# A change to a kernel

A Trainium2 kernel in Tile for eight cores. Each change is traced through the code before it is run; then its result is given, and at the end why.

## The reference

~~~python
import jax, jax.numpy as jnp
from jax import lax
import numpy as np
D_MODEL = 2048
BATCH = 1
SEQ = 256
DEPTH = 1
PLE_DIM = 256
CONV_WIDTH = D_MODEL // 2
CONV_K = 3
HG_DK = 128
HG_DV = 128
HG_HEADS = (D_MODEL // 2) // HG_DV
CHUNK = 32
D_FF = ((8 * D_MODEL // 3 + 127) // 128) * 128
LN_EPS = 1e-5
RMS_EPS = 1e-6
ALPHA = (2.0 * DEPTH) ** 0.25
BETA = (8.0 * DEPTH) ** -0.25
MIX_SIZES = (CONV_WIDTH,) * 3 + (HG_HEADS * HG_DK,) * 2 + (HG_HEADS * HG_DV,) * 2 + (D_MODEL,) * 2
MIX_COLS = sum(MIX_SIZES)
kernel_name = "hybrid_conv_hgrn2_macaron_deepnorm"
def _split_points():
    return [int(s) for s in np.cumsum(MIX_SIZES)[:-1]]
def layer_norm(x, g, b):
    xf = x.astype(jnp.float32)
    mu = xf.mean(-1, keepdims=True)
    var = jnp.square(xf - mu).mean(-1, keepdims=True)
    y = (xf - mu) * lax.rsqrt(var + LN_EPS) * g.astype(jnp.float32) + b.astype(jnp.float32)
    return y.astype(x.dtype)
def swiglu(x, w_in, w_out):
    a, u = jnp.split(x @ w_in, 2, axis=-1)
    return (jax.nn.silu(a) * u) @ w_out
def causal_dwconv(u, w):
    return lax.conv_general_dilated(
        u, w[:, None, :].astype(u.dtype), window_strides=(1,), padding=[(CONV_K - 1, 0)],
        dimension_numbers=("NWC", "WIO", "NWC"), feature_group_count=u.shape[-1])
def short_conv_mixer(b_gate, c_gate, h, w_conv):
    return b_gate * causal_dwconv(c_gate * h, w_conv)
def chunked_gla(q, k, v, logf):
    bsz, s, h, dk = q.shape
    dv = v.shape[-1]
    n = s // CHUNK
    def to_chunks(t):
        return t.reshape(bsz, n, CHUNK, h, t.shape[-1]).transpose(1, 0, 3, 2, 4)
    qc, kc, vc, gc = to_chunks(q), to_chunks(k), to_chunks(v), to_chunks(logf)
    causal = jnp.tril(jnp.ones((CHUNK, CHUNK), dtype=bool))[:, :, None]
    def step(state, inp):
        qb, kb, vb, gb = inp
        cum = jnp.cumsum(gb, axis=2)
        o_inter = jnp.einsum('bhck,bhkv->bhcv', qb * jnp.exp(cum), state)
        diff = cum[:, :, :, None, :] - cum[:, :, None, :, :]
        decay = jnp.exp(jnp.where(causal, diff, -jnp.inf))
        scores = jnp.einsum('bhtk,bhsk,bhtsk->bhts', qb, kb, decay)
        o_intra = jnp.einsum('bhts,bhsv->bhtv', scores, vb)
        last = cum[:, :, -1:, :]
        new_state = (jnp.exp(last[:, :, 0, :])[..., None] * state
                     + jnp.einsum('bhsk,bhsv->bhkv', kb * jnp.exp(last - cum), vb))
        return new_state, o_inter + o_intra
    s0 = jnp.zeros((bsz, h, dk, dv), jnp.float32)
    _, o = lax.scan(step, s0, (qc, kc, vc, gc))
    return o.transpose(1, 0, 3, 2, 4).reshape(bsz, s, h, dv)
def hgrn2_mixer(q_raw, f_raw, i_in, g_raw, lower_bound, norm_w):
    bsz, s, _ = q_raw.shape
    f32 = jnp.float32
    q = jax.nn.silu(q_raw.astype(f32)).reshape(bsz, s, HG_HEADS, HG_DK)
    lb = lower_bound.reshape(HG_HEADS, HG_DK)
    f = lb + (1.0 - lb) * jax.nn.sigmoid(f_raw.astype(f32)).reshape(bsz, s, HG_HEADS, HG_DK)
    k = 1.0 - f
    v = i_in.astype(f32).reshape(bsz, s, HG_HEADS, HG_DV)
    o = chunked_gla(q, k, v, jnp.log(f))
    o = o * lax.rsqrt(jnp.mean(jnp.square(o), -1, keepdims=True) + RMS_EPS) * norm_w.astype(f32)
    o = o * jax.nn.silu(g_raw.astype(f32).reshape(bsz, s, HG_HEADS, HG_DV))
    return o.reshape(bsz, s, HG_HEADS * HG_DV).astype(q_raw.dtype)
def setup_float32(seed: int = 0) -> dict:
    key = jax.random.key(0)
    ks = jax.random.split(key, 18)
    nrm = lambda k, shape, scale: jax.random.normal(k, shape, jnp.float32) * scale
    L = DEPTH
    return {
        "x": nrm(ks[0], (BATCH, SEQ, D_MODEL), 1.0),
        "p": nrm(ks[1], (L, BATCH, SEQ, PLE_DIM), 1.0),
        "ln_g": 1.0 + nrm(ks[2], (L, 4, D_MODEL), 0.02),
        "ln_b": nrm(ks[3], (L, 4, D_MODEL), 0.02),
        "ffn1_w_in": nrm(ks[4], (L, D_MODEL, 2 * D_FF), D_MODEL ** -0.5),
        "ffn1_w_out": nrm(ks[5], (L, D_FF, D_MODEL), BETA * D_FF ** -0.5),
        "mix_w_in": nrm(ks[6], (L, D_MODEL, MIX_COLS), D_MODEL ** -0.5),
        "conv_w": nrm(ks[7], (L, CONV_K, CONV_WIDTH), CONV_K ** -0.5),
        "hg_lower_bound": nrm(ks[8], (L + 1, HG_HEADS * HG_DK), 0.1),
        "hg_norm_w": 1.0 + nrm(ks[9], (L, HG_DV), 0.02),
        "branch_w_conv": nrm(ks[10], (L, CONV_WIDTH, D_MODEL), BETA * CONV_WIDTH ** -0.5),
        "branch_w_hgrn": nrm(ks[11], (L, HG_HEADS * HG_DV, D_MODEL), BETA * (HG_HEADS * HG_DV) ** -0.5),
        "mix_w_out": nrm(ks[12], (L, D_MODEL, D_MODEL), BETA * D_MODEL ** -0.5),
        "ffn2_w_in": nrm(ks[13], (L, D_MODEL, 2 * D_FF), D_MODEL ** -0.5),
        "ffn2_w_out": nrm(ks[14], (L, D_FF, D_MODEL), BETA * D_FF ** -0.5),
        "ple_w_gate": nrm(ks[15], (L, D_MODEL, D_MODEL), D_MODEL ** -0.5),
        "ple_w_proj": nrm(ks[16], (L, PLE_DIM, D_MODEL), BETA * PLE_DIM ** -0.5),
    }
def reference_float32(x, p, ln_g, ln_b, ffn1_w_in, ffn1_w_out, mix_w_in, conv_w, hg_lower_bound,
              hg_norm_w, branch_w_conv, branch_w_hgrn, mix_w_out, ffn2_w_in, ffn2_w_out,
              ple_w_gate, ple_w_proj):
    lower_bounds = jnp.cumsum(jax.nn.softmax(hg_lower_bound.astype(jnp.float32), axis=0), axis=0)
    splits = _split_points()
    for i in range(DEPTH):
        x = layer_norm(ALPHA * x + 0.5 * swiglu(x, ffn1_w_in[i], ffn1_w_out[i]), ln_g[i, 0], ln_b[i, 0])
        z = x @ mix_w_in[i]
        b_gate, c_gate, h_conv, q_raw, f_raw, i_in, g_raw, gate_conv, gate_hgrn = jnp.split(z, splits, axis=-1)
        y_conv = short_conv_mixer(b_gate, c_gate, h_conv, conv_w[i])
        y_hgrn = hgrn2_mixer(q_raw, f_raw, i_in, g_raw, lower_bounds[i], hg_norm_w[i])
        merged = (jax.nn.sigmoid(gate_conv) * (y_conv @ branch_w_conv[i])
                  + jax.nn.sigmoid(gate_hgrn) * (y_hgrn @ branch_w_hgrn[i]))
        x = layer_norm(ALPHA * x + merged @ mix_w_out[i], ln_g[i, 1], ln_b[i, 1])
        x = layer_norm(ALPHA * x + 0.5 * swiglu(x, ffn2_w_in[i], ffn2_w_out[i]), ln_g[i, 2], ln_b[i, 2])
        ple = jax.nn.sigmoid(x @ ple_w_gate[i]) * (p[i] @ ple_w_proj[i])
        x = layer_norm(ALPHA * x + ple, ln_g[i, 3], ln_b[i, 3])
    return x
_drawn_inputs = setup_float32
def setup_float32(seed=0):
    import zlib
    import numpy as np
    out = dict(_drawn_inputs(seed))
    spreads = {}
    factors = {'hg_lower_bound': 8.0, 'hg_norm_w': 8.0}
    for name, (base, spread) in spreads.items():
        noise = np.random.default_rng([zlib.crc32(name.encode()), seed]).standard_normal(out[name].shape)
        drawn = base * np.exp(spread * noise) if base else spread * noise
        out[name] = __import__('jax').numpy.asarray(drawn.astype(out[name].dtype))
    for name, factor in factors.items():
        out[name] = (out[name] * factor).astype(out[name].dtype)
    return out
def setup_inputs():
    return {k: jnp.asarray(v).astype(jnp.bfloat16) for k, v in setup_float32(0).items()}
def reference(**inputs):
    out = reference_float32(**{k: v.astype(jnp.float32) for k, v in inputs.items()})
    return jax.tree.map(lambda v: v.astype(jnp.bfloat16), out)
~~~

## The kernel

This version passes the check below. Parts that the changes do not touch are left out, as marked.

~~~python
import numpy as np
import ml_dtypes
from concourse import mybir
import concourse.bass as bass
from concourse.kernels.custom_comms import mesh
S8 = ("core_a", "core_b", "hbm")
RG = [list(range(8))]
BF = mybir.dt.bfloat16
I32 = mybir.dt.int32
F32 = mybir.dt.float32
ACT = mybir.ActivationFunctionType
ALU = mybir.AluOpType
AX = mybir.AxisListType.X
ET = mybir.EngineType
ALPHA = 2.0 ** 0.25
LN_EPS = 1e-5
RMS_EPS = 1e-6
FF = 688
KT = [128, 128, 128, 128, 128, 48]
def input_shard_spec():
    return {
        "ffn1_w_out": (None, S8, None),
        "ffn2_w_out": (None, S8, None),
        "conv_w": (None, None, S8),
        "hg_lower_bound": (None, S8),
        "branch_w_conv": (None, None, S8),
        "branch_w_hgrn": (None, None, S8),
        "mix_w_out": (None, S8, None),
        "ple_w_gate": (None, None, S8),
        "ple_w_proj": (None, None, S8),
    }
def _levels():
    s = np.arange(128)[:, None]
    t = np.arange(128)[None, :]
    out = np.full((128, 128), -1.0, np.float32)
    for l in range(7):
        m = 64 >> l
        out[(s // (2 * m) == t // (2 * m)) & ((s // m) % 2 == 0) & ((t // m) % 2 == 1)] = l
    out[s == t] = 7
    return out
def kernel(tc, ins, outs):
    nc = tc.nc
    PE, V, A, G, SP = nc.tensor, nc.vector, nc.scalar, nc.gpsimd, nc.sync
# ... lines 44 to 50 left out
    with tc.sbuf_pool(name="wts", bufs=1) as wp, tc.sbuf_pool(name="acts", bufs=1) as ap, \
# ... lines 52 to 54 left out
        def bank(n, dt=F32):
            return pp.tile([128, 512 if dt == F32 else 1024], dt, name=f"bank{n}", tag=f"bank{n}")
        issued = []
        window = [1600000]
        def wload(out, in_, nbytes):
            i = SP.dma_start(out=out, in_=in_)
            acc = 0
            for prev, n in reversed(issued):
                acc += n
                if acc + nbytes > window[0]:
                    tc.add_manual_dep(i.ins, prev.ins.name, sync_dep, reason="load window")
                    break
            issued.append((i, nbytes))
        x_d = ins["x"][0]
        xraw = [ap.tile([128, 2048], BF, name=f"xraw{h}", tag=f"xraw{h}") for h in range(2)]
        for c in range(2):
            wload(xraw[0][:, c * 1024:(c + 1) * 1024], x_d[0:128, c * 1024:(c + 1) * 1024], 128 * 2048)
        ident = ap.tile([128, 128], BF, name="ident")
        A.dma_start(out=ident[:], in_=ident_d[:, :])
        onesr = ap.tile([128, 128], BF, name="onesr")
        V.memset(onesr[:], 1.0 / 128.0)
        wins = [wp.tile([128, 1408], BF, name=f"win{k}") for k in range(16)]
        for t in wins:
            V.memset(t[:, 1392:1408], 0.0)
        wtail = wp.tile([128, 2048], BF, name="wtail")
        V.memset(wtail[:], 0.0)
        hTs = [ap.tile([128, 6, 128], BF, name=f"hT{h}") for h in range(2)]
        for t in hTs:
            V.memset(t[64:128, 5, :], 0.0)
        masks = ap.tile([128, 8, 128], BF, name="masks")
        lev = wk.tile([128, 128], BF, name="lev", tag="SX")
        A.dma_start(out=lev[:], in_=levels_d[:, :])
        for l in range(8):
            G.tensor_scalar(masks[:, l, :], lev[:], float(l), None, op0=ALU.is_equal)
        raws = [ap.tile([64, 128], BF, name=f"raw_{key}") for key in ("ln_g", "ln_b")]
        craw = ap.tile([6, 128], BF, name="craw")
        praw = ap.tile([128, 2, 256], BF, name="praw")
        def load_small():
            for key, raw in zip(("ln_g", "ln_b"), raws):
                wload(raw[:], ins[key][0].rearrange("l (j p) -> (l j) p", p=128), 20000)
            wload(craw[0:3, :], ins["conv_w"][0], 10000)
            wload(craw[3:5, :], ins["hg_lower_bound"][:, :], 10000)
            wload(craw[5:6, :], ins["hg_norm_w"][:, :], 10000)
        def load_small2():
            wload(praw[:], ins["p"][0, 0].rearrange("(h t) c -> t h c", h=2), 128 * 1024)
        def load_ffn(n, otags, mid=None):
# ... lines 101 to 115 left out
            for k in range(6):
                t = wtail if k == 5 else wp.tile([128, 2048], BF, name=f"wout{n}_{k}", tag=otags[k])
# ... lines 118 to 124 left out
        def load_mix():
# ... lines 126 to 128 left out
            for nm, lo, hi in (("hg", 3, 7), ("cv", 0, 3), ("gt", 0, 2)):
                ts = []
                for k in range(16):
                    if k % 4 == 0:
                        c = 128 * (hi - lo) if nm != "gt" else 512
                        t = wp.tile([128, 4, c], BF, name=f"mix_{nm}{k // 4}", tag=f"mix_{nm}{k // 4}")
# ... lines 135 to 145 left out
        def load_rows(key, nk, cols, tag):
            per = 2048 // cols
            ts = []
            for i in range((nk + per - 1) // per):
                n = min(per, nk)
                t = wp.tile([128, n, cols], BF, name=f"w_{key}{i}", tag=tag[i])
                if n > 1:
                    for c in range(0, n, n // 2):
                        r0 = (i * per + c) * 128
                        wload(t[:, c:c + n // 2], ins[key][0, r0:r0 + n * 64, :].rearrange("(k p) n -> p k n", p=128), n * 64 * cols * 2)
                else:
                    for c in range(0, cols, cols // 2):
                        wload(t[:, 0, c:c + cols // 2], ins[key][0, i * 128:(i + 1) * 128, c:c + cols // 2], 64 * cols * 2)
                ts += [t[:, k, :] for k in range(n)]
            return ts
        def mm(dst, lhsT, rhs, start, stop):
            PE.matmul(dst, lhsT, rhs, start=start, stop=stop)
        def a2a(h, send, recv):
            mesh.tile_mesh_alltoall_device(tc, recv, send, replica_groups=RG, stream=f"s{h}")
        def allgather(h, dst, mine, pat="R p f -> S p R f"):
            mesh.tile_mesh_allgather_device(tc, dst, mine, pat, replica_groups=RG, stream=f"s{h}")
        def gather_many(stream, pairs, order=None):
            with tc.collective(replica_groups=RG, shared_outs=[d for d, _ in pairs], sems=len(pairs), stream=stream) as cc:
                incs = [cc.remote_dma_broadcast_einops(d, m, remote_sem=sem, repeat="R p f -> S p R f")
                        for (d, m), sem in zip(pairs, cc.sems)]
                for n in order or range(len(pairs)):
                    cc.wait_inc(cc.sems[n], incs[n], acquire=[pairs[n][0]])
        def ffn_k(h, banks, k, x, ms=range(11)):
            for m in ms:
                bk = banks[m // 4]
                mm(bk[:, (m % 4) * 128:(m % 4 + 1) * 128], wins[k][:, m * 128:(m + 1) * 128], x(k),
                   k == 0 and m % 4 == 0, k == 15 and m in (3, 7, 10))
        def ffn_end(h, banks, k0, x, hook=None):
            for ms in (range(0, 4), range(4, 8), range(8, 11)):
                for k in range(k0, 16):
                    ffn_k(h, banks, k, x, ms)
                if ms[0] == 0 and hook is not None:
                    hook()
        def ffn_act(h, banks, hook=None, early=False):
            hT = hTs[h]
            sa = w1.tile([128, 6, 128], F32, name="sa", tag="D")
            v3 = lambda t: t.rearrange("p (a b) -> p a b", b=128)
            A.activation(sa[:, 0:4, :].rearrange("p a b -> p (a b)"), banks[0][:], ACT.Silu)
            def first():
                V.tensor_mul(hT[0:64, 0:3, :], sa[0:64, 0:3, :], v3(banks[1][64:128, 128:512]))
                V.tensor_mul(hT[64:128, 0:2, :], sa[64:128, 0:2, :], v3(banks[1][0:64, 256:512]))
            if early:
                first()
            A.activation(sa[:, 4, :], banks[1][:, 0:128], ACT.Silu)
            A.activation(sa[0:64, 5, :], banks[1][0:64, 128:256], ACT.Silu)
            if not early:
                first()
            if hook is not None:
                hook()
            V.tensor_mul(hT[0:64, 3:6, :], sa[0:64, 3:6, :], v3(banks[2][64:128, 0:384]))
            V.tensor_mul(hT[64:128, 2:5, :], sa[64:128, 2:5, :], v3(banks[2][0:64, 0:384]))
        def down_q(h, q, send, lhs, rhs, nk, engs, bn, scale=None):
            b = bank(bn)
            for k in range(nk):
                for j in range(4):
                    mm(b[:, j * 128:(j + 1) * 128], lhs(k, q * 4 + j), rhs(k), k == 0 and j == 0, k == nk - 1 and j == 3)
            dst = send[:, :, q * 4:(q + 1) * 4, :].rearrange("p s j t -> p j s t")
            src = b[:].rearrange("p (j s t) -> p j s t", j=4, s=8)
            if engs[q] == "v":
                if scale is None:
                    V.tensor_copy(dst, src)
                else:
                    V.tensor_scalar(dst, src, scale, None, op0=ALU.mult)
            else:
                A.activation(dst, src, ACT.Copy, scale=1.0 if scale is None else scale)
        def ffn_down_q(h, q, send, w, engs, bn):
            down_q(h, q, send, lambda k, j: w[1][k][:, j * 128:(j + 1) * 128], lambda k: hTs[h][:, k, :], 6, engs, bn)
        def down_pairs(send, w, bns, hook=None):
            db = [bank(n) for n in bns]
            k01, k25 = (0, 1), (2, 3, 4, 5)
            for n, (q, ks) in enumerate(((0, k01), (1, k01), (2, k01), (3, k01), (0, k25), (1, k25), (2, k25), (3, k25))):
                for k in ks:
                    for j in range(4):
                        mm(db[q][:, j * 128:(j + 1) * 128], w[1][k][:, (q * 4 + j) * 128:(q * 4 + j + 1) * 128], hTs[1][:, k, :],
                           k == 0 and j == 0, k == 5 and j == 3)
                if n == 2 and hook is not None:
                    hook()
                if 5 in ks:
                    dst = send[:, :, q * 4:(q + 1) * 4, :].rearrange("p s j t -> p j s t")
                    src = db[q][:].rearrange("p (j s t) -> p j s t", j=4, s=8)
                    if q < 3:
                        A.copy(dst, src)
                    else:
                        V.tensor_copy(dst[:, 0:2], src[:, 0:2])
                        A.copy(dst[:, 2:4], src[:, 2:4])
        recvs = [ap.tile([128, 8, 256], BF, name=f"recv{h}") for h in range(2)]
        xalls = [ap.tile([128, 8, 256], BF, name=f"xall{h}") for h in range(2)]
        yalls = [ap.tile([128, 8, 256], BF, name=f"yall{h}", tag=f"yall{h}") for h in range(0)]
        def new_send():
            return wk.tile([128, 8, 16, 16], BF, name="send", tag="send")
        def rs(h, send):
            a2a(h, send[:].rearrange("p s j t -> p s (j t)"), recvs[h][:])
        def ln_sum(h, pe=None):
            if pe is not None:
                r0 = bank(pe)[:, 0:256]
                for r in range(8):
                    mm(r0, ident[:], recvs[h][:, r, :], r == 0, r == 7)
                return r0
            rv = recvs[h][:].rearrange("p r f -> p (r f)")
            r2 = w1.tile([128, 1024], BF, name="r2", tag="r2")
            V.tensor_add(r2[:], rv[:, 0:1024], rv[:, 1024:2048])
            r1 = w1.tile([128, 512], BF, name="r1", tag="SM")
            V.tensor_add(r1[:], r2[:, 0:512], r2[:, 512:1024])
            r0 = w1.tile([128, 256], F32, name="r0")
            V.tensor_add(r0[:], r1[:, 0:256], r1[:, 256:512])
            return r0[:]
        def ln_y(r0, scale, axh):
            y = wk.tile([128, 2, 256], F32, name="y")
            V.scalar_tensor_tensor(y[:, 0, :], r0, scale, axh[:].rearrange("p j t -> p (j t)"), op0=ALU.mult, op1=ALU.add)
            return y
        def ln_stats(h, y, act=False):
            st = wk.tile([128, 2, 16], F32, name="st")
            yr = y[:].rearrange("p a (j t) -> p a t j", j=16)
            if act:
                A.activation(y[:, 1, :], y[:, 0, :], ACT.Square)
                V.tensor_reduce(st[:, 0, :], yr[:, 0], op=ALU.add, axis=AX)
                V.tensor_reduce(st[:, 1, :], yr[:, 1], op=ALU.add, axis=AX)
            else:
                V.tensor_mul(y[:, 1, :], y[:, 0, :], y[:, 0, :])
                V.tensor_reduce(st[:], yr, op=ALU.add, axis=AX)
            return st
        def ln_mm(st, bn):
            b = bank(bn)
            PE.matmul(b[:, 0:32], onesd[:], st[:].rearrange("p a t -> p (a t)"), start=True, stop=True)
            return b
        bc = lambda v: v.unsqueeze(1).to_broadcast([128, 16, 16])
        bj = lambda v: v.unsqueeze(2).to_broadcast([128, 16, 16])
        def ln_head(y, b):
            s2 = wk.tile([128, 4, 16], F32, name="s2")
            mean, v_, r_, t_ = (s2[:, i, :] for i in range(4))
            V.tensor_copy(mean, b[:, 0:16])
            V.scalar_tensor_tensor(t_, b[:, 0:16], -1.0, mean, op0=ALU.mult, op1=ALU.mult)
            V.tensor_add(v_, b[:, 16:32], t_)
            A.activation(r_, v_, ACT.Abs_reciprocal_sqrt, bias=epsl[:])
            return mean, r_
        def ln_mid(y, mr, li):
            yn = wk.tile([128, 16, 16], F32, name="yn")
            V.tensor_sub(yn[:], y[:, 0, :].rearrange("p (j t) -> p j t", j=16), bc(mr[0]))
            V.tensor_mul(yn[:], yn[:], bj(lng[:, li, :]))
            return yn
        def ln_tail(yn, mr, li):
            V.tensor_mul(yn[:], yn[:], bc(mr[1]))
            yb = wk.tile([128, 16, 16], BF, name="yb")
            dst = yb[:].rearrange("p t j -> p j t") if li == 2 else yb[:]
            V.tensor_tensor(dst, yn[:], bj(lnb[:, li, :]), op=ALU.add)
            return yb
        def ln_apply(h, y, b, li):
            mr = ln_head(y, b)
            yn = ln_mid(y, mr, li)
            return ln_tail(yn, mr, li), yn
        def ln_resid(h, yn, li):
            a = ap.tile([128, 16, 16], F32, name=f"ax{li}_{h}", tag=f"axn{h}{li % 2}")
            V.scalar_tensor_tensor(a[:], yn[:], ALPHA, bj(lnba[:, li, :]), op0=ALU.mult, op1=ALU.add)
            return a
        def ln_finish(h, y, b, li):
            yb, yn = ln_apply(h, y, b, li)
            allgather(h, xalls[h][:], yb[:].rearrange("p j t -> p (j t)"))
            return ln_resid(h, yn, li) if li < 2 else None
        xf = [lambda j, h=h: xalls[h][:, :, j * 16:(j + 1) * 16] for h in range(2)]
        ffn1 = load_ffn(1, [f"wout{k}" for k in range(5)])
        def warm(n, bn):
            b = bank(bn)
            for _ in range(n):
                PE.matmul(b[:, 0:128], onesr[:], onesr[:], start=True, stop=True)
        warm(28, 5)
        xT = [ap.tile([128, 16, 128], BF, name=f"xT{h}", tag=f"yall{h}") for h in range(2)]
        def x_transpose(h):
            for q in range(2):
                b = bank(6 + q, BF)
                for j in range(8):
                    PE.transpose(b[:, j * 128:(j + 1) * 128], xraw[h][:, (q * 8 + j) * 128:(q * 8 + j + 1) * 128], ident[:])
                dst = xT[h][:, q * 8:(q + 1) * 8, :].rearrange("p a b -> p (a b)")
                (V.tensor_copy if q == 0 else A.copy)(dst, b[:])
# ... lines 324 to 326 left out
        sends = [new_send(), None]
        def down_ko(send, w, k, dbk):
            for j in range(16):
                mm(dbk[j // 4][:, (j % 4) * 128:(j % 4 + 1) * 128], w[1][k][:, j * 128:(j + 1) * 128], hTs[0][:, k, :],
                   k == 0 and j % 4 == 0, k == 5 and j % 4 == 3)
        BK = (2, 3, 5, 7, 9, 12, 14)
# ... lines 333 to 353 left out
        cst = ap.tile([128, 8], F32, name="cst")
        lng = ap.tile([128, 4, 16], F32, name="lng")
        lnb = ap.tile([128, 4, 16], F32, name="lnb")
        lnba = ap.tile([128, 4, 16], F32, name="lnba")
        lbt = ap.tile([128, 6], F32, name="lbt")
        normw = cst[:, 5:6]
        fA, fB, lbn = lbt[:, 2:3], lbt[:, 3:4], lbt[:, 4:5]
        epsr = ap.tile([128, 1], F32, name="epsr")
        V.memset(epsr[:], RMS_EPS)
        epsl = ap.tile([128, 1], F32, name="epsl")
        V.memset(epsl[:], LN_EPS)
        scr = ap.tile([128, 1], F32, name="scr")
        def act_set(fn):
            A.activation(scr[:], epsr[:], fn)
        SILU, RSQ = ACT.Silu, ACT.Abs_reciprocal_sqrt
        onesd = ap.tile([128, 128], F32, name="onesd")
        V.memset(onesd[:], 1.0 / 2048.0)
        axs = [ap.tile([128, 16, 16], F32, name=f"ax0_{h}", tag=f"axn{h}1") for h in range(2)]
# ... lines 372 to 393 left out
        def stats0():
            yy.append(ln_y(r0, 0.5, axs[0]))
            act_set(RSQ)
            yy.append(ln_stats(0, yy[0], act=True))
        ffn_act(1, bks[1], stats0)
        y0, st0 = yy
        sends[1] = new_send()
        ax1 = [None, None]
        def ln1():
            ax1[0] = ln_finish(0, y0, ln_mm(st0, 3), 0)
            act_set(SILU)
# ... lines 405 to 413 left out
        def load_emb(k):
            if k == 2:
                load_small2()
            else:
                wpj.extend(load_rows("ple_w_proj", 2, 256, ["mix_cv0"]))
        ffn2 = load_ffn(2, ["mix_hg0", "mix_hg1", "mix_hg2", "mix_hg3", "mix_gt0"], load_emb)
        wg = load_rows("ple_w_gate", 16, 256, ["mix_gt2", "mix_gt3"])
        class Half:
            pass
        HS = [Half(), Half()]
        def group(nm, h, k0, k1):
            n = 3 if nm == "cv" else 4
            o = HS[h]
            if k0 == 0:
                setattr(o, nm, bank({"hg": (0, 0), "cv": (1, 7), "gt": (6, 6)}[nm][h]))
            bk = getattr(o, nm)
            for k in range(k0, k1):
                for m in range(n):
                    mm(bk[:, m * 128:(m + 1) * 128], mixw[nm][k][:, m * 128:(m + 1) * 128], xf[h](k),
                       k == 0 and m == 0, k == 15 and m == n - 1)
        def gla_act(h):
            o, b0 = HS[h], HS[h].hg
            o.suf = w1.tile([128, 128], F32, name="suf")
            o.pre = w1.tile([128, 128], F32, name="pre")
            V.memset(o.suf[:], 1.0)
            th = w1.tile([128, 128], F32, name="th")
            o.kq = wk.tile([128, 2, 128], BF, name="kq")
# ... lines 441 to 444 left out
            o.vT = w1.tile([128, 128], BF, name="vT")
            A.copy(o.vT[:], b0[:, 256:384])
            o.sg = wk.tile([128, 128], F32, name="sg")
            A.activation(o.sg[:], b0[:, 384:512], ACT.Silu)
        def gla_levels(h, lo, hi):
            o = HS[h]
            if lo == 0:
                o.KD = wk.tile([128, 6, 128], BF, name="KD")
                o.QD = wk.tile([128, 7, 128], BF, name="QD")
                V.tensor_mul(o.QD[:, 0, :], o.pre[:], o.kq[:, 1, :])
            for l in range(lo, hi):
                m = 1 << l
                sv = o.suf[:].rearrange("p (n w) -> p n w", w=2 * m)
                pv = o.pre[:].rearrange("p (n w) -> p n w", w=2 * m)
                bcd = [128, 64 // m, m]
                if l < 6 or h == 0:
                    V.tensor_mul(sv[:, :, 0:m], sv[:, :, 0:m], pv[:, :, 2 * m - 1:2 * m].to_broadcast(bcd))
                if l < 6 or h == 1:
                    V.tensor_mul(pv[:, :, m:2 * m], pv[:, :, m:2 * m], pv[:, :, m - 1:m].to_broadcast(bcd))
                if l < 6:
                    V.tensor_mul(o.KD[:, l, :], o.suf[:], o.kq[:, 0, :])
                    V.tensor_mul(o.QD[:, l + 1, :], o.pre[:], o.kq[:, 1, :])
                else:
                    o.x = ap.tile([128, 128], BF, name=f"kx{h}")
                    V.tensor_mul(o.x[:], (o.suf, o.pre)[h][:], o.kq[:, h, :])
        def gla_v(h):
            o = HS[h]
            tb = bank((7, 0)[h], BF)
            PE.transpose(tb[:, 0:128], o.vT[:], ident[:])
            o.v = ap.tile([128, 128], BF, name=f"v{h}")
            A.copy(o.v[:], tb[:, 0:128])
        def gla_scores(h):
            o = HS[h]
            s0, s1 = bank((3, 5)[h]), bank((4, 0)[h])
            o.SM = w1.tile([128, 8, 128], BF, name="SM", tag="D")
            for l in range(8):
                sb = s0 if l < 4 else s1
                kk = o.kq[:, 0, :] if l in (6, 7) else o.KD[:, 5 - l, :]
                qq = o.kq[:, 1, :] if l == 7 else o.QD[:, 6 - l, :]
                mm(sb[:, (l % 4) * 128:(l % 4 + 1) * 128], kk, qq, True, True)
            if h == 1:
                o.ob = bank(1)
                mm(o.ob[:, 128:256], HS[0].x[:], o.x[:], True, True)
            for c, sb in ((0, s0), (1, s1)):
                sl = slice(c * 4, c * 4 + 4)
                V.tensor_mul(o.SM[:, sl, :].rearrange("p a b -> p (a b)"), sb[:], masks[:, sl, :].rearrange("p a b -> p (a b)"))
            if h == 1:
                o.SX = wk.tile([128, 128], BF, name="SX")
                A.copy(o.SX[:], o.ob[:, 128:256])
        def gla_out(h):
            o = HS[h]
            if h == 0:
                o.ob = bank(5)
            for l in range(8):
                mm(o.ob[:, 0:128], o.v[:], o.SM[:, l, :], l == 0, l == 7 and h == 0)
            if h == 1:
                mm(o.ob[:, 0:128], HS[0].v[:], o.SX[:], False, True)
            o.o2 = wk.tile([128, 128], BF, name="o2")
            A.activation(o.o2[:], o.ob[:, 0:128], ACT.Square)
            o.on = w1.tile([128, 128], F32, name="on")
            V.scalar_tensor_tensor(o.on[:], o.ob[:, 0:128], normw, o.sg[:], op0=ALU.mult, op1=ALU.mult)
        def gla_norm(h):
            o = HS[h]
            mm(o.ob[:, 256:384], onesr[:], o.o2[:], True, True)
            rs_ = w1.tile([128, 128], F32, name="rs")
            A.activation(rs_[:], o.ob[:, 256:384], ACT.Abs_reciprocal_sqrt, bias=epsr[:])
            V.tensor_mul(o.ysend[:, 1, :], o.on[:], rs_[:])
            o.yall = ap.tile([128, 8, 256], BF, name="yall", tag=f"yall{h}")
            allgather(h, o.yall[:], o.ysend[:].rearrange("p a b -> p (a b)"))
        def conv(h):
            o, b1 = HS[h], HS[h].cv
            o.ysend = wk.tile([128, 2, 128], BF, name="ysend")
            cc = w1.tile([128, 384], F32, name="cc", tag="r2")
            A.copy(cc[:], b1[:, 0:384])
            o.u = ap.tile([128, 130], F32, name=f"u{h}")
            if h == 0:
                G.memset(o.u[:, 0:2], 0.0)
            else:
                G.tensor_copy(o.u[:, 0:2], HS[0].u[:, 128:130])
            G.tensor_mul(o.u[:, 2:130], cc[:, 128:256], cc[:, 256:384])
            o.cc = cc
        def conv_taps(h):
            o, cc = HS[h], HS[h].cc
            cvt = w1.tile([128, 3, 128], F32, name="cvt", tag="SM")
            for i in range(3):
                A.activation(cvt[:, i, :], o.u[:, i:i + 128], ACT.Copy, scale=cst[:, i:i + 1])
            G.tensor_add(cvt[:, 0, :], cvt[:, 0, :], cvt[:, 1, :])
            G.tensor_add(cvt[:, 0, :], cvt[:, 0, :], cvt[:, 2, :])
            G.tensor_mul(o.ysend[:, 0, :], cvt[:, 0, :], cc[:, 0:128])
        def gates(h):
            o = HS[h]
            o.tg = wk.tile([128, 4, 128], F32, name="tg")
            A.activation(o.tg[:].rearrange("p a b -> p (a b)"), o.gt[:], ACT.Tanh, scale=0.5)
        def branch_mm(h, g):
            o = HS[h]
            bb = bank((2, (5, 0)[h])[g])
            wt = (bwc, bwh)[g]
            for jj in range(2):
                for r in range(8):
                    mm(bb[:, jj * 128:(jj + 1) * 128], wt[r][:, jj * 128:(jj + 1) * 128],
                       o.yall[:, r, g * 128:(g + 1) * 128], r == 0, r == 7)
            if g == 0:
                o.mg2 = w1.tile([128, 512], F32, name="mg2", tag="SM")
            sl = slice(g * 256, g * 256 + 256)
            V.scalar_tensor_tensor(o.mg2[:, sl], o.tg[:].rearrange("p a b -> p (a b)")[:, sl], 1.0, bb[:, 0:256], op0=ALU.add, op1=ALU.mult)
        def branch_end(h):
            o = HS[h]
            o.mg = wk.tile([128, 2, 128], BF, name="mg")
            V.tensor_add(o.mg[:].rearrange("p a b -> p (a b)"), o.mg2[:, 0:256], o.mg2[:, 256:512])
        def mixout(h, engs):
            o = HS[h]
            send = new_send()
            for q in range(4):
                down_q(h, q, send, lambda k, j: wmo[k][:, j * 128:(j + 1) * 128], lambda k: o.mg[:, k, :], 2, engs,
                       ((1, 3, 4, 2), (0, 5, 4, 1))[h][q], 0.5)
            rs(h, send)
        group("hg", 0, 0, 16)
        r1 = ln_sum(1, pe=2)
        gla_act(0)
        act_set(RSQ)
        y1 = ln_y(r1, 0.5, axs[1])
        st1 = ln_stats(1, y1)
        group("cv", 0, 0, 8)
        b1 = ln_mm(st1, 7)
        mr1 = ln_head(y1, b1)
        yn1 = ln_mid(y1, mr1, 0)
        yb1 = ln_tail(yn1, mr1, 0)
        allgather(1, xalls[1][:], yb1[:].rearrange("p j t -> p (j t)"))
        gla_levels(0, 0, 7)
        group("cv", 0, 8, 16)
        gla_v(0)
        conv(0)
        conv_taps(0)
        warm(16, 3)
        group("hg", 1, 0, 10)
        gla_scores(0)
        group("hg", 1, 10, 16)
        gla_out(0)
        group("gt", 0, 0, 3)
        gla_norm(0)
        act_set(SILU)
        gla_act(1)
        ax1[1] = ln_resid(1, yn1, 0)
        group("gt", 0, 3, 16)
        gla_v(1)
        gates(0)
        act_set(RSQ)
        gla_levels(1, 0, 3)
        branch_mm(0, 0)
        branch_mm(0, 1)
        branch_end(0)
        gla_levels(1, 3, 6)
        group("cv", 1, 0, 5)
        mixout(0, "aaaa")
        gla_levels(1, 6, 7)
        group("cv", 1, 5, 12)
        gla_scores(1)
        group("cv", 1, 12, 16)
        conv(1)
        group("gt", 1, 0, 1)
        gla_out(1)
        conv_taps(1)
        y0 = ln_y(ln_sum(0, pe=3), 1.0, ax1[0])
        st0 = ln_stats(0, y0, act=True)
        gla_norm(1)
        group("gt", 1, 1, 4)
        pT = ap.tile([128, 2, 2, 128], BF, name="pT")
        bp = bank(1, BF)
        for hh in range(2):
            for c in range(2):
                PE.transpose(bp[:, (hh * 2 + c) * 128:(hh * 2 + c + 1) * 128], praw[:, hh, c * 128:(c + 1) * 128], ident[:])
        A.copy(pT[:].rearrange("p a b c -> p (a b c)"), bp[:, 0:512])
        group("gt", 1, 4, 6)
        ax2 = [None, None]
        ax2[0] = ln_finish(0, y0, ln_mm(st0, 4), 1)
        group("gt", 1, 6, 16)
        act_set(SILU)
        gates(1)
        act_set(RSQ)
        branch_mm(1, 0)
        branch_mm(1, 1)
        branch_end(1)
        pjs = []
        for h in range(2):
            b = bank((7, 3)[h])
            for c in range(2):
                mm(b[:, 0:256], pT[:, h, c, :], wpj[c], c == 0, c == 1)
            pj = wk.tile([128, 256], F32, name="pj")
            V.tensor_scalar(pj[:], b[:, 0:256], 0.5, None, op0=ALU.mult)
            pjs.append(pj)
        fb = ((7, 6, 3), (0, 4, 5))
        bks = [[bank(n) for n in fb[0]], None]
        mixout(1, "aaaa")
        for k in range(5):
            ffn_k(0, bks[0], k, xf[0])
        y1 = ln_y(ln_sum(1), 1.0, ax1[1])
        st1 = ln_stats(1, y1)
        for k in range(5, 9):
            ffn_k(0, bks[0], k, xf[0])
        ax2[1] = ln_finish(1, y1, ln_mm(st1, 2), 1)
        act_set(SILU)
        for k in range(9, 12):
            ffn_k(0, bks[0], k, xf[0])
        ffn_end(0, bks[0], 12, xf[0])
        ffn_act(0, bks[0])
        bks[1] = [bank(n) for n in fb[1]]
        wgs = []
        for i in range(2):
            t = wp.tile([128, 8, 256], BF, name=f"wgs{i}", tag=f"wout{i}")
            for k in range(8):
                wgs.append(t[:, k, :])
        sends = [new_send(), None]
        for k in range(5):
            ffn_k(1, bks[1], k, xf[1])
        dbk = [bank(n) for n in (1, 2, 7, 6)]
        kb = 5
        for k, n in enumerate((0, 0, 0, 0, 0, 0)):
            down_ko(sends[0], ffn2, k, dbk)
            for _ in range(n):
                ffn_k(1, bks[1], kb, xf[1])
                kb += 1
        for q in range(4):
            dst = sends[0][:, :, q * 4:(q + 1) * 4, :].rearrange("p s j t -> p j s t")
            (V.tensor_copy if q % 2 == 0 else A.copy)(dst, dbk[q][:].rearrange("p (j s t) -> p j s t", j=4, s=8))
        rs(0, sends[0])
        ax3 = [None, None]
        for j in range(16):
            A.activation(wgs[j], wg[j], ACT.Copy, scale=lng[:, 2, j:j + 1])
        lgb = wk.tile([128, 16, 33], BF, name="lgb", tag="QD")
        G.memset(lgb[:], 0.0)
        G.tensor_copy(lgb[:, :, 0], lng[:, 2, :])
        G.tensor_copy(lgb[:, :, 32], lnb[:, 2, :])
        y0 = ln_y(ln_sum(0), 0.5, ax2[0])
        st0 = ln_stats(0, y0, act=True)
        while kb < 9:
            ffn_k(1, bks[1], kb, xf[1])
            kb += 1
        ffn_end(1, bks[1], 9, xf[1])
        ffn_act(1, bks[1], early=True)
        act_set(RSQ)
        ax3[0] = ln_finish(0, y0, ln_mm(st0, 3), 2)
        act_set(SILU)
        out = outs[0][0]
        x3 = [xalls[h][:].rearrange("p r f -> p (r f)").rearrange("p (n j) -> p n j", j=16) for h in range(2)]
        fgb = ap.tile([128, 2, 256], BF, name="fgb")
        crow2 = wk.tile([33, 256], BF, name="crow2", tag="tg")
        G.memset(crow2[:], 0.0)
        for i, key in enumerate(("ln_g", "ln_b")):
            wload(fgb[:, i, :], ins[key][0, 3:4, bass.ds(pid * 256, 256)].to_broadcast([128, 256]), 128 * 512)
            wload(crow2[i * 32:i * 32 + 1, :], ins[key][0, 2:3, bass.ds(pid * 256, 256)], 512)
        gown = wk.tile([128, 2], F32, name="gown")
        V.tensor_copy(gown[:], lng[:, 2, bass.ds(pidv * 2, 2)])
        gd = wk.tile([128, 2, 128], BF, name="gd", tag="QD")
        for c in range(2):
            V.tensor_scalar(gd[:, c, :], ident[:], gown[:, c:c + 1], None, op0=ALU.mult)
        def own_cols(h):
            xr = wk.tile([128, 2, 128], BF, name="xr")
            V.tensor_copy(xr[:], x3[h][:, :, bass.ds(pidv * 2, 2)].rearrange("p n j -> p j n"))
            return xr
        def ple(h, xr):
            bs = (bank(3), bank(4))
            b2 = bank(5, BF)
            tp = w1.tile([128, 256], F32, name="tp", tag="SM")
            y = wk.tile([128, 2, 256], F32, name="y")
            fs = wk.tile([128, 2, 2], F32, name="fs")
            for c in range(2):
                PE.transpose(b2[:, c * 128:(c + 1) * 128], xr[:, c, :], ident[:])
            for c in range(2):
                sl = slice(c * 128, (c + 1) * 128)
                for j in range(16):
                    mm(bs[c][:, 0:128], x3[h][:, :, j], wg[j][:, sl], j == 0, j == 15)
                A.activation(tp[:, sl], bs[c][:, 0:128], ACT.Tanh, scale=0.5)
                if c == 1:
                    act_set(RSQ)
                V.scalar_tensor_tensor(tp[:, sl], tp[:, sl], 1.0, pjs[h][:, sl], op0=ALU.add, op1=ALU.mult)
                V.scalar_tensor_tensor(y[:, 0, sl], b2[:, sl], ALPHA, tp[:, sl], op0=ALU.mult, op1=ALU.add, accum_out=fs[:, c, 0:1])
                A.activation(y[:, 1, sl], y[:, 0, sl], ACT.Square, accum_out=fs[:, c, 1:2])
            return y, fs
        def ple_folded(h, rw, xr, out0):
            bs = (bank(7), bank(1))
            b2 = bank(2)
            tp = w1.tile([128, 256], F32, name="tp", tag="SM")
            y = wk.tile([128, 2, 256], F32, name="y")
            fs = wk.tile([128, 2, 2], F32, name="fs")
            col = wk.tile([128, 2], F32, name="col")
            dg = w1.tile([128, 8, 16], F32, name="dg", tag="D")
            srv = sr[:].rearrange("p r (a t) -> p a r t", a=3)
            V.tensor_copy(rw[:], srv[0:33, 2])
            V.scalar_tensor_tensor(dg[:], srv[:, 1], 0.5, ident[:].rearrange("p (r t) -> p r t", r=8),
                                   op0=ALU.mult, op1=ALU.mult, accum_out=col[:, 0:1])
            V.tensor_scalar(col[:, 1:2], col[:, 0:1], 2.0 * ALPHA, None, op0=ALU.mult)
            rwv = rw[:].rearrange("p r t -> p (r t)")
            for c in range(2):
                sl = slice(c * 128, (c + 1) * 128)
                for j in range(16):
                    mm(bs[c][:, 0:128], x3[h][:, :, j], wgs[j][:, sl], j == 0, False)
                if c == 0:
                    for d in range(2):
                        mm(b2[:, d * 128:(d + 1) * 128], xr[:, d, :], gd[:, d, :], d == 0, False)
            for c in range(2):
                sl = slice(c * 128, (c + 1) * 128)
                mm(bs[c][:, 0:128], rwv, crow[:, sl], False, True)
                A.activation(tp[:, sl], bs[c][:, 0:128], ACT.Tanh, scale=col[:, 0:1])
            mm(b2[:, 0:256], rwv, crow2[:], False, True)
            for c in range(2):
                sl = slice(c * 128, (c + 1) * 128)
                V.scalar_tensor_tensor(tp[:, sl], tp[:, sl], 1.0, pjs[h][:, sl], op0=ALU.add, op1=ALU.mult)
                V.scalar_tensor_tensor(y[:, 0, sl], b2[:, sl], col[:, 1:2], tp[:, sl], op0=ALU.mult, op1=ALU.add, accum_out=fs[:, c, 0:1])
                if c == 0:
                    A.activation(y[:, 1, sl], y[:, 0, sl], ACT.Square, accum_out=fs[:, c, 1:2])
                else:
                    last = V.scalar_tensor_tensor(y[:, 1, sl], y[:, 0, sl], 1.0, y[:, 0, sl], op0=ALU.mult, op1=ALU.mult, accum_out=fs[:, c, 1:2])
            gather_many("s1", [out0, (frv[h], fs[:].rearrange("p c a -> p (c a)"))], (1, 0))
            return y, last
        def final_stats(fr):
            s8 = wk.tile([128, 8], F32, name="s8")
            sm, m, q, v, r = s8[:, 0:2], s8[:, 2:3], s8[:, 3:4], s8[:, 4:5], s8[:, 5:6]
            V.tensor_reduce(sm, fr[:].rearrange("p n a -> p a n"), op=ALU.add, axis=AX)
            V.scalar_tensor_tensor(q, s8[:, 0:1], -1.0, s8[:, 0:1], op0=ALU.mult, op1=ALU.mult)
            V.tensor_scalar(m, s8[:, 0:1], 1.0 / 2048.0, None, op0=ALU.mult)
            V.scalar_tensor_tensor(v, s8[:, 1:2], 2048.0, q, op0=ALU.mult, op1=ALU.add)
            A.activation(r, v, ACT.Abs_reciprocal_sqrt, scale=1.0 / 2048.0 ** 2, bias=epsl[:])
            return m, r
        falls = [None, None]
        def final(h, y, mr, pool=False):
            m, r = mr
            fo = wk.tile([128, 256], BF, name="fo")
            if pool:
                G.tensor_scalar(y[:, 1, :], y[:, 0, :], m, r, op0=ALU.subtract, op1=ALU.mult)
                G.tensor_mul(y[:, 1, :], y[:, 1, :], fgb[:, 0, :])
                G.tensor_add(fo[:], y[:, 1, :], fgb[:, 1, :])
            else:
                V.scalar_tensor_tensor(y[:, 1, :], y[:, 0, :], m, fgb[:, 0, :], op0=ALU.subtract, op1=ALU.mult)
                V.scalar_tensor_tensor(fo[:], y[:, 1, :], r, fgb[:, 1, :], op0=ALU.mult, op1=ALU.add)
            fall = ap.tile([128, 2048], BF, name=f"fall{h}", tag=f"xraw{h}")
            falls[h] = fall
            fv = fall[:].rearrange("p (r f) -> p r f", r=8)
            if h == 0:
                return fv, fo[:]
            gather_many("s1", [(fv[g * 32:(g + 1) * 32], fo[g * 32:(g + 1) * 32, :]) for g in range(4)])
        def store(h, after=None):
            i = SP.dma_start(out=out[h * 128:(h + 1) * 128, :], in_=falls[h][:])
            if after is not None:
                tc.add_manual_dep(i.ins, after.ins.name, sync_dep, reason="small gather first")
        sends[1] = new_send()
        xr0 = own_cols(0)
        down_pairs(sends[1], ffn2, (7, 6, 1, 2))
        rs(1, sends[1])
        fr = [ap.tile([128, 16, 2], F32, name=f"fr{h}") for h in range(2)]
        frv = [f[:].rearrange("p (r c) a -> p r (c a)", r=8) for f in fr]
        sr = wk.tile([128, 8, 48], F32, name="sr", tag="KD")
        tail = [xalls[1][:], frv[0], sr[:]]
        incs = [0] * len(tail)
        cc = None
        def send_one(n, mine):
            incs[n] = cc.remote_dma_broadcast_einops(tail[n], mine, remote_sem=cc.sems[n], repeat="R p f -> S p R f")
        def recv_one(n):
            cc.wait_inc(cc.sems[n], incs[n], acquire=[tail[n]])
        def last_sum():
            r0 = bank(0)[:, 0:256]
            for r in range(6):
                mm(r0, ident[:], recvs[1][:, r, :], r == 0, r == 5)
            axr = wk.tile([128, 256], F32, name="axr", tag="yn")
            V.tensor_add(axr[:], recvs[1][:, 6, :], recvs[1][:, 7, :])
            V.scalar_tensor_tensor(axr[:], axr[:], 0.5, ax2[1][:].rearrange("p j t -> p (j t)"), op0=ALU.mult, op1=ALU.add)
            y16 = wk.tile([128, 16, 16], BF, name="yb")
            V.scalar_tensor_tensor(y16[:].rearrange("p t j -> p j t"), r0.rearrange("p (j t) -> p j t", j=16), 0.5, axr[:].rearrange("p (j t) -> p j t", j=16),
                                   op0=ALU.mult, op1=ALU.add)
            send_one(0, y16[:].rearrange("p t j -> p (t j)"))
            recv_one(0)
            sq = wk.tile([128, 16, 16], F32, name="sq", tag="yn")
            A.activation(sq[:], y16[:], ACT.Square)
            st = wk.tile([128, 2, 16], F32, name="st")
            V.tensor_reduce(st[:, 0, :], y16[:], op=ALU.add, axis=AX)
            V.tensor_reduce(st[:, 1, :], sq[:], op=ALU.add, axis=AX)
            return st
        f0 = ple(0, xr0)
        block = tc.collective(replica_groups=RG, shared_outs=tail, sems=3, stream="s1")
# ... lines 823 to 826 left out
        for j in range(12):
            mm(cb[0:33, 0:256], lgb[:, j, :], wg[j], j == 0, False)
        b1 = ln_mm(st1, 3)
        for j in range(12, 16):
            mm(cb[0:33, 0:256], lgb[:, j, :], wg[j], False, j == 15)
        crow = wk.tile([33, 256], BF, name="crow", tag="kq")
        rw = wk.tile([33, 8, 16], BF, name="rw", tag="kq")
        ns = wk.tile([128, 3, 16], F32, name="ns")
        nt = wk.tile([128, 2, 16], F32, name="nt")
        A.activation(nt[:, 0, :], b1[:, 0:16], ACT.Square)
        V.tensor_scalar(ns[:, 0, :], b1[:, 0:16], -1.0, None, op0=ALU.mult)
        V.tensor_scalar(ns[:, 2, :], b1[:, 0:16], -1.0, None, op0=ALU.mult)
        V.scalar_tensor_tensor(nt[:, 1, :], b1[:, 16:32], LN_EPS, nt[:, 0, :], op0=ALU.add, op1=ALU.subtract)
        A.activation(ns[:, 1, :], nt[:, 1, :], ACT.Abs_reciprocal_sqrt)
        V.scalar_tensor_tensor(ns[32:33, 2, :], nt[32:33, 1, :], 0.0, ns[32:33, 1, :], op0=ALU.max, op1=ALU.mult)
# ... lines 842 to 847 left out
        m0 = final_stats(fr[0])
        act_set(SILU)
        out0 = final(0, f0[0], m0)
        f1 = ple_folded(1, rw, xr1, out0)
        act_set(RSQ)
        store(0, f1[1])
        final(1, f1[0], final_stats(fr[1]))
# ... lines 855 to 857 left out
~~~

## The check

Each version is built for the chip and then run in the instruction-level simulator with its race detector on. The run must end, and the outputs must be finite and agree with the reference within bounds. A version can fail by a data race, a semaphore race, a deadlock, NaN or inf, wrong values, a read of memory that it has not written, or a refusal by the build. The simulator fills memory that was never written with NaN and refuses most reads of bytes that still belong to an earlier tile. Tile gives a tile its slot at its first write; tiles of one tag take their slots in the order in which the code first writes them, while other ready work may be reordered; a deadlock over slots is found when the kernel is built. The race detector takes semaphore waits and drains, with what follows from them, as order. Queue order serves between TensorE's matmuls and transposes, except in the row-tile case below; on another engine it does not order a compute instruction's write after an earlier compute instruction's read, whatever the distance. It also counts as data races, when nothing orders them, two engines on one PSUM bank and 32-partition quadrant, reads included; two matmuls from different row tiles of one tiling mode into one bank and quadrant; and two Pool instructions in which different Q7 cores both read or both write the same 16 partitions, the cores being counted from each operand's start partition. A wait on an engine's compute instruction covers its earlier compute instructions. Most reads of SBUF or PSUM bytes last written under another tensor's name are refused, padding included.

## Change 1, to the kernel above

~~~diff
--- before.py
+++ after.py
@@ -215,7 +215,7 @@
                 A.activation(dst, src, ACT.Copy, scale=1.0 if scale is None else scale)
         def ffn_down_q(h, q, send, w, engs, bn):
             down_q(h, q, send, lambda k, j: w[1][k][:, j * 128:(j + 1) * 128], lambda k: hTs[h][:, k, :], 6, engs, bn)
-        def down_pairs(send, w, bns, hook=None):
+        def down_pairs(send, w, bns, hook=None, hk=2):
             db = [bank(n) for n in bns]
             k01, k25 = (0, 1), (2, 3, 4, 5)
             for n, (q, ks) in enumerate(((0, k01), (1, k01), (2, k01), (3, k01), (0, k25), (1, k25), (2, k25), (3, k25))):
@@ -223,7 +223,7 @@
                     for j in range(4):
                         mm(db[q][:, j * 128:(j + 1) * 128], w[1][k][:, (q * 4 + j) * 128:(q * 4 + j + 1) * 128], hTs[1][:, k, :],
                            k == 0 and j == 0, k == 5 and j == 3)
-                if n == 2 and hook is not None:
+                if n == hk and hook is not None:
                     hook()
                 if 5 in ks:
                     dst = send[:, :, q * 4:(q + 1) * 4, :].rearrange("p s j t -> p j s t")
@@ -545,12 +545,17 @@
                        o.yall[:, r, g * 128:(g + 1) * 128], r == 0, r == 7)
             if g == 0:
                 o.mg2 = w1.tile([128, 512], F32, name="mg2", tag="SM")
-            sl = slice(g * 256, g * 256 + 256)
-            V.scalar_tensor_tensor(o.mg2[:, sl], o.tg[:].rearrange("p a b -> p (a b)")[:, sl], 1.0, bb[:, 0:256], op0=ALU.add, op1=ALU.mult)
-        def branch_end(h):
-            o = HS[h]
-            o.mg = wk.tile([128, 2, 128], BF, name="mg")
-            V.tensor_add(o.mg[:].rearrange("p a b -> p (a b)"), o.mg2[:, 0:256], o.mg2[:, 256:512])
+                o.mg = wk.tile([128, 2, 128], BF, name="mg")
+            tv = o.tg[:].rearrange("p a b -> p (a b)")
+            if g == 0:
+                V.scalar_tensor_tensor(o.mg2[:, 0:256], tv[:, 0:256], 1.0, bb[:, 0:256], op0=ALU.add, op1=ALU.mult)
+                return
+            for jj in range(2):
+                lo = slice(jj * 128, jj * 128 + 128)
+                sl = slice(256 + jj * 128, 384 + jj * 128)
+                V.scalar_tensor_tensor(o.mg2[:, sl], tv[:, sl], 1.0, bb[:, lo], op0=ALU.add, op1=ALU.mult)
+            for jj in range(2):
+                V.tensor_add(o.mg[:, jj, :], o.mg2[:, jj * 128:jj * 128 + 128], o.mg2[:, 256 + jj * 128:384 + jj * 128])
         def mixout(h, engs):
             o = HS[h]
             send = new_send()
@@ -592,7 +597,6 @@
         gla_levels(1, 0, 3)
         branch_mm(0, 0)
         branch_mm(0, 1)
-        branch_end(0)
         gla_levels(1, 3, 6)
         group("cv", 1, 0, 5)
         mixout(0, "aaaa")
@@ -608,22 +612,22 @@
         st0 = ln_stats(0, y0, act=True)
         gla_norm(1)
         group("gt", 1, 1, 4)
+        group("gt", 1, 4, 7)
+        ax2 = [None, None]
+        ax2[0] = ln_finish(0, y0, ln_mm(st0, 4), 1)
+        group("gt", 1, 7, 10)
         pT = ap.tile([128, 2, 2, 128], BF, name="pT")
         bp = bank(1, BF)
         for hh in range(2):
             for c in range(2):
                 PE.transpose(bp[:, (hh * 2 + c) * 128:(hh * 2 + c + 1) * 128], praw[:, hh, c * 128:(c + 1) * 128], ident[:])
         A.copy(pT[:].rearrange("p a b c -> p (a b c)"), bp[:, 0:512])
-        group("gt", 1, 4, 6)
-        ax2 = [None, None]
-        ax2[0] = ln_finish(0, y0, ln_mm(st0, 4), 1)
-        group("gt", 1, 6, 16)
+        group("gt", 1, 10, 16)
         act_set(SILU)
         gates(1)
         act_set(RSQ)
         branch_mm(1, 0)
         branch_mm(1, 1)
-        branch_end(1)
         pjs = []
         for h in range(2):
             b = bank((7, 3)[h])
@@ -668,7 +672,7 @@
             (V.tensor_copy if q % 2 == 0 else A.copy)(dst, dbk[q][:].rearrange("p (j s t) -> p j s t", j=4, s=8))
         rs(0, sends[0])
         ax3 = [None, None]
-        for j in range(16):
+        for j in range(10):
             A.activation(wgs[j], wg[j], ACT.Copy, scale=lng[:, 2, j:j + 1])
         lgb = wk.tile([128, 16, 33], BF, name="lgb", tag="QD")
         G.memset(lgb[:], 0.0)
@@ -682,8 +686,14 @@
         ffn_end(1, bks[1], 9, xf[1])
         ffn_act(1, bks[1], early=True)
         act_set(RSQ)
-        ax3[0] = ln_finish(0, y0, ln_mm(st0, 3), 2)
-        act_set(SILU)
+        def ln3():
+            ax3[0] = ln_finish(0, y0, ln_mm(st0, 3), 2)
+            act_set(SILU)
+            for j in range(10, 16):
+                if j < 13:
+                    A.activation(wgs[j], wg[j], ACT.Copy, scale=lng[:, 2, j:j + 1])
+                else:
+                    V.tensor_scalar(wgs[j], wg[j], lng[:, 2, j:j + 1], None, op0=ALU.mult)
         out = outs[0][0]
         x3 = [xalls[h][:].rearrange("p r f -> p (r f)").rearrange("p (n j) -> p n j", j=16) for h in range(2)]
         fgb = ap.tile([128, 2, 256], BF, name="fgb")
@@ -788,7 +798,7 @@
                 tc.add_manual_dep(i.ins, after.ins.name, sync_dep, reason="small gather first")
         sends[1] = new_send()
         xr0 = own_cols(0)
-        down_pairs(sends[1], ffn2, (7, 6, 1, 2))
+        down_pairs(sends[1], ffn2, (7, 6, 1, 2), ln3, 0)
         rs(1, sends[1])
         fr = [ap.tile([128, 16, 2], F32, name=f"fr{h}") for h in range(2)]
         frv = [f[:].rearrange("p (r c) a -> p r (c a)", r=8) for f in fr]
~~~

### Trace

**Step 1. The hunks.**
- `down_pairs` gains `hk=2`, and the hook fires at `n == hk`. This touches banks 7, 6, 1, 2 only through the caller.
- `branch_mm` absorbs `branch_end`: `o.mg` is allocated at g == 0, the g == 1 product is split into two 128-column pieces, and two adds follow. Touched: bank 2, banks 5/0, tags "SM" and `mg`.
- The call `branch_end(0)` is removed.
- The `pT` block (bank 1) moves behind `ln_finish(0, ..., 1)`. The "gt" slices become 1-4, 4-7, 7-10, 10-16, and `branch_end(1)` is removed.
- The `wgs` scaling loop shrinks to j = 0..9.
- `ln_finish(0, y0, ln_mm(st0, 3), 2)`, `act_set(SILU)` and scaling j = 10..15 move into `ln3()`. Touched: bank 3, `xalls[0]`, stream s0, tiles `wgs0`/`wgs1`.
- `down_pairs(sends[1], ffn2, (7, 6, 1, 2), ln3, 0)` now calls it.

**Step 2. Does the split in `branch_mm` cover the same elements?** At g = 0, `mg2[:, 0:256]` = (tg[0:256] + 1) * bb[0:256]. At g = 1, jj = 0: `lo` is 0:128 and `sl` is 256:384. At jj = 1: `lo` is 128:256 and `sl` is 384:512. The adds give mg[:, 0] = mg2[0:128] + mg2[256:384] and mg[:, 1] = mg2[128:256] + mg2[384:512], which is the old sum. Each product has one PSUM operand (`bb`), and the adds read only SBUF, so the operands are legal on VectorE.

Every byte of `mg` is written before `mixout` reads `o.mg[:, k, :]` for k = 0, 1. Its first write still comes after both products, where `branch_end` wrote it, with nothing else traced between, so its place among first writes stands. Both `branch_end` call sites go with the function, so no stale name is left.

**Step 3. Do the "gt" slices for half 1 still add up?** `group("gt", 1, 0, 1)` allocates bank 6 with k0 == 0. The later calls run k = 1..3, 4..6, 7..9, 10..15. The start flag falls only at k = 0, m = 0, and the stop at k = 15, m = 3. All sixteen k appear once. They read `xf[1]`, that is `xalls[1]`. The interposed `ln_finish(0, ..., 1)` gathers into `xalls[0]`, a different tile.

**Step 4. Does the moved `pT` block meet a bank still in use?** Bank 1 holds `HS[1].ob`, whose last reader is the activation on `o.ob[:, 256:384]` in `gla_norm(1)`, traced before both the old and the new position. The next user is `mixout(1)`, which takes banks (0, 5, 4, 1) and comes later. `ln_mm(st0, 4)` uses bank 4. `pT` is read in the `pjs` loop, still after `A.copy(pT...)`. `praw` is loaded earlier, by `load_small2` through `load_emb`; the call site inside `load_ffn` is partly left out, but the move only makes the read later.

**Step 5. Are all sixteen `wgs` slices written before their reader?** j = 0..9 are written in the loop, so `wgs1` gets its first write at j = 8. j = 10, 11, 12 are written by ScalarE and 13, 14, 15 by VectorE inside `ln3`. The VectorE form has an SBUF tensor and a [128, 1] fp32 pointer scalar, both starting at partition 0. The reader is `wgs[j][:, sl]` in `ple_folded`, called far below. `lgb` and `cb` use `wg`, not `wgs`. This closes.

**Step 6. What does the hook at n = 0 do to the PSUM groups of `down_pairs`?** At n = 0, q = 0 and ks = (0, 1): eight matmuls go into bank 7, start at k = 0, j = 0. Then `ln3` runs `ln_mm(st0, 3)`, one fp32 matmul with start into bank 3, columns 0:32. Per the Trainium skill's PSUM page, a first matmul clears bits only in its own 2 KiB bank, so bank 7's open group keeps its bits. n = 1, 2, 3 open banks 6, 1, 2; n = 4..7 finish them. Bank 3 was last part of `bks[0]`, read by `ffn_act(0)` long before. The open sums survive.

`y0` and `st0` are closed over and looked up when `ln3` is called. Between their assignment and `down_pairs` nothing printed rebinds them, so they are the half-0 values.

**Step 7. Who reads the products of `ln3` between its old and new places?** The products are `ax3[0]` (None for li = 2, unused) and `xalls[0]`. The code between the old place and the call contains `x3` (views only), `fgb`, `crow2`, `gown` and `gd`, none of which reads `xalls`. Then come these lines:

`xr0 = own_cols(0)`
`down_pairs(sends[1], ffn2, (7, 6, 1, 2), ln3, 0)`

`own_cols(0)` runs `V.tensor_copy(xr[:], x3[h][:, :, bass.ds(pidv * 2, 2)]...)`, and `x3[0]` is a view of `xalls[0]`. Its position relative to the gather has therefore flipped. Before the change the gather into `xalls[h]` inside `ln_finish` was traced first; now the copy is.

**Step 8. Which bytes does that copy take?** Tile derives dependencies from trace order, so the copy depends on the earlier writer of `xalls[0]`, and the later gather is ordered after the copy as a write after a read. The earlier writer is `ax2[0] = ln_finish(0, y0, ln_mm(st0, 4), 1)`. So `xr0` is taken from the second normalization's output, which fed ffn2, not from the third's.

The layout is wrong as well. For li = 1, `ln_tail` uses `dst = yb[:]`, so each rank's 256 columns run (j, t). For li = 2 it writes `yb[:].rearrange("p t j -> p j t")`, so they run (t, j). `x3` is `"p (n j) -> p n j", j=16`, which presumes (t, j). Read on the old data, element (n, j) with n = 16r + a is column 16a + j inside rank r: feature block a at token j. For n = 0, j = 2 it fetches block 0 of token 2, where block 2 of token 0 was wanted. For n = 127, j = 2: r = 7, a = 15, giving block 15 of token 114 instead of block 2 of token 127.

**Step 9. Is `xr0` used or replaced before it matters?** `f0 = ple(0, xr0)` transposes `xr[:, c, :]` into `b2`, and the residual is formed by `V.scalar_tensor_tensor(y[:, 0, sl], b2[:, sl], ALPHA, tp[:, sl], ...)`. No printed line refreshes `xr0`. The gate matmuls in `ple` read `x3[h][:, :, j]` after `ln3`, so the gate is right, while the residual ALPHA * x is wrong. The residual is the dominant term of the last normalization's input, of order 1 per element. The sums `fs`, and through `final_stats` the mean and scale, follow it. Output rows 0..127 are therefore scrambled, far beyond rounding.

**Step 10. Could it fail earlier in another way?** The old bytes of `xalls[0]` are written, finite and under the same tile name, so there is no NaN and no refused read. The copy against the later remote writes is a read followed by a gather on the same tile, which Tile tracks through `shared_outs` and readiness; the helper's body is not printed. No printed wait makes a cycle: `xr0`'s inputs are long ready, and `ln3` needs `y0`, `st0` and free banks. `xr` is first written before `yb`, but they have separate default tags. The buffer counts of `wk` and `w1` are left out, so no slot total is formed.

**Step 11. Weighing.** The `branch_mm` split, the `pT` move, the `wgs` split and the bank use hold. The certain fault is `own_cols(0)` standing ahead of `ln3`: on every schedule it copies the previous layer's activations in another layout. The forecast is finite outputs that disagree with the reference over the first 128 tokens.

Verdict before the run: it gives wrong values (chance of passing: 3 in 100).

### Result

The version gave wrong values.

~~~text
AssertionError: relative error 9.327465e-01 > 2e-2
assert 0.9327464594732147 < 0.02
~~~

## Trying a fix

Steps 7 to 9 already found this fault: `xr0 = own_cols(0)` copies `xalls[0]` before `ln3` gathers the third normalization into it. The relative error 9.327465e-01 against 2e-2 fits a wrong residual over rows 0 to 127. The copy has to be traced after `ln3`; behind `down_pairs` does that.

~~~diff
--- before.py
+++ after.py
@@ -798,7 +798,7 @@
                 tc.add_manual_dep(i.ins, after.ins.name, sync_dep, reason="small gather first")
         sends[1] = new_send()
-        xr0 = own_cols(0)
         down_pairs(sends[1], ffn2, (7, 6, 1, 2), ln3, 0)
         rs(1, sends[1])
+        xr0 = own_cols(0)
         fr = [ap.tile([128, 16, 2], F32, name=f"fr{h}") for h in range(2)]
         frv = [f[:].rearrange("p (r c) a -> p r (c a)", r=8) for f in fr]
~~~

With the copy behind `ln3`, `xr0` takes the third normalization in its (t, j) layout, and `ple(0, xr0)` still follows it. The remaining risk is order: the tile `xr` now gets its first write after `yb` and the send copies, and the left-out lines take `xr1` later, which stays behind it. No tag sees two tiles swapped except through such left-out lines. The other parts of the change were traced as sound, so a pass is likely. Chance of passing: 88 in 100.

The patched version passed the check.

The pass confirms that the misplaced copy was the fault and that no second one that the check finds hid behind it; the patched version was not run on a chip. The patch cures it and keeps every hunk of the change, giving up only the copy's place ahead of `down_pairs`. Directly behind `down_pairs`, before `rs(1, sends[1])`, should also serve, since the copy would still be traced after `ln3`. That the left-out lines take `xr1` later is a guess.

## Why change 1 failed

Tile orders accesses as the code traces them, so a read placed above a later-called hook depends on the older writer. Before the change `ax3[0] = ln_finish(...)` stood as straight-line code above `own_cols(0)`, and that protected the copy. A chip would run the same misordered program and likewise give wrong results (not run): the dependency itself points at the older data.

The trace in hindsight. The forecast was right. Steps 7 and 8 decided it, by following `x3` back to `xalls[0]` and seeing the copy traced before the gather. One wording is off: step 11 says "copies the previous layer's activations", where the data is the previous normalization's output, as step 8 has it, since `DEPTH = 1`. Step 1 also lists `wgs0` among the tiles touched by `ln3`; j = 10..15 all lie in `wgs1`, which holds j = 8..15. Neither slip bears on the verdict. Step 10 left the unprinted gather helper and pool counts open; the patched version keeps `ln3` and the `branch_mm` split and passes, so those doubts close as far as the check goes.

To carry over. When straight-line code is moved into a hook that runs later, list every read between the old place and the call, through views such as `x3`, of a buffer the moved code writes, and every write of a buffer it reads or writes. Tile orders such a read after the older write, and where that write filled the bytes, stale finite values result.
